# Per-half layer-norm statistics in the output and embedding loops, and an earlier low-part split of the first embedding tile

A Trainium2 kernel in raw Bass, reviewed for correctness before it was run.

## The reference

~~~python
import math
import jax, jax.numpy as jnp
from jax import lax
import numpy as np
D_MODEL = 1024
BATCH = 1
SEQ = 512
DEPTH = 1
CHUNK = 64
PLE_DIM = 256
SG_BLOCK = 128
SG_GROUPS = 4
SG_WIDTH = 512
SG_GROUP_CH = SG_WIDTH // SG_GROUPS
SB_HEADS = 8
SB_HEAD_DIM = 64
SB_WIDTH = SB_HEADS * SB_HEAD_DIM
SB_QBLOCK = 128
IN_SIZES = (SG_WIDTH, SG_WIDTH, SB_WIDTH, SB_WIDTH, SB_WIDTH, D_MODEL, D_MODEL)
IN_PROJ_WIDTH = 2 * SG_WIDTH + 3 * SB_WIDTH + 2 * D_MODEL
IN_SPLITS = (SG_WIDTH, 2 * SG_WIDTH, 2 * SG_WIDTH + SB_WIDTH, 2 * SG_WIDTH + 2 * SB_WIDTH,
             2 * SG_WIDTH + 3 * SB_WIDTH, 2 * SG_WIDTH + 3 * SB_WIDTH + D_MODEL)
N_EXPERTS = 64
N_GROUPS = 8
TOPK_GROUPS = 4
TOP_K = 8
EXPERT_FF = 256
SHARED_FF = 256
ROUTED_SCALE = 2.5
MOE_BLOCK = 128
LN_EPS = 1e-5
DEEPNORM_ALPHA = (2.0 * DEPTH) ** 0.25
DEEPNORM_BETA = (8.0 * DEPTH) ** -0.25
kernel_name = "hybrid_sgmlp_stickbreak_moe_deepnorm"
def layer_norm(x, g, b):
    xf = x.astype(jnp.float32)
    mu = jnp.mean(xf, axis=-1, keepdims=True)
    xc = xf - mu
    var = jnp.mean(jnp.square(xc), axis=-1, keepdims=True)
    y = xc * lax.rsqrt(var + LN_EPS)
    return (y * g.astype(jnp.float32) + b.astype(jnp.float32)).astype(x.dtype)
def spatial_gating(u, v, ln_g, ln_b, w_s, b_s):
    bsz, seq, _ = u.shape
    nb = seq // SG_BLOCK
    v = layer_norm(v, ln_g, ln_b).reshape(bsz, nb, SG_BLOCK, SG_GROUPS, SG_GROUP_CH)
    pos = jnp.arange(SG_BLOCK)
    mask = (pos[None, :] // CHUNK) <= (pos[:, None] // CHUNK)
    w = jnp.where(mask[None], w_s, jnp.zeros_like(w_s))
    s = jnp.einsum('gij,bnjgc->bnigc', w, v) + b_s.T[None, None, :, :, None]
    return u * s.reshape(bsz, seq, SG_WIDTH)
def stick_breaking_attention(q, k, v):
    bsz, seq, _, _ = q.shape
    q = q.transpose(0, 2, 1, 3)
    k = k.transpose(0, 2, 1, 3)
    v = v.transpose(0, 2, 1, 3)
    scale = 1.0 / math.sqrt(SB_HEAD_DIM)
    outs = []
    for blk in range(seq // SB_QBLOCK):
        lo = blk * SB_QBLOCK
        hi = lo + SB_QBLOCK
        z = jnp.einsum('bhqd,bhkd->bhqk', q[:, :, lo:hi], k[:, :, :hi]).astype(jnp.float32) * scale
        t_idx = lo + jnp.arange(SB_QBLOCK)[:, None]
        s_idx = jnp.arange(hi)[None, :]
        causal = s_idx < t_idx
        log_1m = jnp.where(causal, jax.nn.log_sigmoid(-z), 0.0)
        tail = lax.cumsum(log_1m, axis=3, reverse=True) - log_1m
        a = jnp.where(causal, jnp.exp(jax.nn.log_sigmoid(z) + tail), 0.0)
        outs.append(jnp.einsum('bhqk,bhkd->bhqd', a.astype(v.dtype), v[:, :, :hi]))
    o = jnp.concatenate(outs, axis=2)
    return o.transpose(0, 2, 1, 3).reshape(bsz, seq, SB_WIDTH)
def moe_ffn(x, router_w, router_bias, w_gate, w_up, w_down, sh_gate, sh_up, sh_down):
    bsz, seq, dm = x.shape
    n_tok = bsz * seq
    xf = x.reshape(n_tok, dm)
    scores = jax.nn.sigmoid((xf @ router_w).astype(jnp.float32))
    sel = scores + router_bias.astype(jnp.float32)
    grp = jnp.sum(lax.top_k(sel.reshape(n_tok, N_GROUPS, N_EXPERTS // N_GROUPS), 2)[0], axis=-1)
    _, gidx = lax.top_k(grp, TOPK_GROUPS)
    gmask = jnp.any(gidx[:, :, None] == jnp.arange(N_GROUPS)[None, None, :], axis=1)
    emask = jnp.repeat(gmask, N_EXPERTS // N_GROUPS, axis=1)
    _, eidx = lax.top_k(jnp.where(emask, sel, -jnp.inf), TOP_K)
    wsel = jnp.take_along_axis(scores, eidx, axis=1)
    wsel = wsel / jnp.sum(wsel, axis=-1, keepdims=True) * ROUTED_SCALE
    n_assign = n_tok * TOP_K
    flat_e = eidx.reshape(n_assign).astype(jnp.int32)
    flat_tok = jnp.repeat(jnp.arange(n_tok, dtype=jnp.int32), TOP_K)
    flat_w = wsel.reshape(n_assign)
    order = jnp.argsort(flat_e)
    sorted_e = flat_e[order]
    counts = jnp.bincount(flat_e, length=N_EXPERTS).astype(jnp.int32)
    starts = jnp.cumsum(counts) - counts
    padded = (counts + MOE_BLOCK - 1) // MOE_BLOCK * MOE_BLOCK
    pad_ends = jnp.cumsum(padded)
    pad_starts = pad_ends - padded
    dest = pad_starts[sorted_e] + jnp.arange(n_assign, dtype=jnp.int32) - starts[sorted_e]
    n_blocks = n_assign // MOE_BLOCK + N_EXPERTS
    n_rows = n_blocks * MOE_BLOCK
    row_tok = jnp.full((n_rows,), n_tok, jnp.int32).at[dest].set(flat_tok[order])
    row_w = jnp.zeros((n_rows,), jnp.float32).at[dest].set(flat_w[order])
    block_e = jnp.minimum(jnp.searchsorted(pad_ends, jnp.arange(n_blocks, dtype=jnp.int32) * MOE_BLOCK,
                                           side='right'), N_EXPERTS - 1)
    x_pad = jnp.concatenate([xf, jnp.zeros((1, dm), xf.dtype)], axis=0)
    def expert_block(args):
        tok, e = args
        xb = x_pad[tok]
        hb = jax.nn.silu(xb @ w_gate[e]) * (xb @ w_up[e])
        return hb @ w_down[e]
    yb = lax.map(expert_block, (row_tok.reshape(n_blocks, MOE_BLOCK), block_e))
    yb = yb.reshape(n_rows, dm) * row_w[:, None].astype(yb.dtype)
    routed = jax.ops.segment_sum(yb, row_tok, num_segments=n_tok + 1)[:n_tok]
    shared = (jax.nn.silu(xf @ sh_gate) * (xf @ sh_up)) @ sh_down
    return (routed + shared).reshape(bsz, seq, dm)
def setup_inputs(seed: int = 0) -> dict:
    key = jax.random.key(seed)
    ks = jax.random.split(key, 26)
    L = DEPTH
    D = D_MODEL
    def nrm(k, shape, scale):
        return jax.random.normal(k, shape, jnp.float32) * scale
    return {
        "x": nrm(ks[0], (BATCH, SEQ, D), 1.0),
        "p": nrm(ks[1], (DEPTH, BATCH, SEQ, PLE_DIM), 1.0),
        "ln_in_g": 1.0 + nrm(ks[2], (D,), 0.02),
        "ln_in_b": nrm(ks[3], (D,), 0.02),
        "w_in": nrm(ks[4], (L, D, IN_PROJ_WIDTH), D ** -0.5),
        "sg_ln_g": 1.0 + nrm(ks[5], (L, SG_WIDTH), 0.02),
        "sg_ln_b": nrm(ks[6], (L, SG_WIDTH), 0.02),
        "sg_w_s": nrm(ks[7], (L, SG_GROUPS, SG_BLOCK, SG_BLOCK), SG_BLOCK ** -0.5),
        "sg_b_s": 1.0 + nrm(ks[8], (L, SG_GROUPS, SG_BLOCK), 0.1),
        "w_branch_a": nrm(ks[9], (L, SG_WIDTH, D), SG_WIDTH ** -0.5),
        "w_branch_b": nrm(ks[10], (L, SB_WIDTH, D), SB_WIDTH ** -0.5),
        "w_out": nrm(ks[11], (L, D, D), D ** -0.5 * DEEPNORM_BETA),
        "ln1_g": 1.0 + nrm(ks[12], (L, D), 0.02),
        "ln1_b": nrm(ks[13], (L, D), 0.02),
        "router_w": nrm(ks[14], (L, D, N_EXPERTS), D ** -0.5),
        "router_bias": nrm(ks[15], (L, N_EXPERTS), 0.01),
        "moe_w_gate": nrm(ks[16], (L, N_EXPERTS, D, EXPERT_FF), D ** -0.5),
        "moe_w_up": nrm(ks[17], (L, N_EXPERTS, D, EXPERT_FF), D ** -0.5),
        "moe_w_down": nrm(ks[18], (L, N_EXPERTS, EXPERT_FF, D), EXPERT_FF ** -0.5 * DEEPNORM_BETA),
        "sh_w_gate": nrm(ks[19], (L, D, SHARED_FF), D ** -0.5),
        "sh_w_up": nrm(ks[20], (L, D, SHARED_FF), D ** -0.5),
        "sh_w_down": nrm(ks[21], (L, SHARED_FF, D), SHARED_FF ** -0.5 * DEEPNORM_BETA),
        "ple_w_proj": nrm(ks[22], (L, PLE_DIM, D), PLE_DIM ** -0.5 * DEEPNORM_BETA),
        "ple_w_gate": nrm(ks[23], (L, D, D), D ** -0.5),
        "ln2_g": 1.0 + nrm(ks[24], (L, D), 0.02),
        "ln2_b": nrm(ks[25], (L, D), 0.02),
    }
def reference(x, p, ln_in_g, ln_in_b, w_in, sg_ln_g, sg_ln_b, sg_w_s, sg_b_s, w_branch_a, w_branch_b,
              w_out, ln1_g, ln1_b, router_w, router_bias, moe_w_gate, moe_w_up, moe_w_down,
              sh_w_gate, sh_w_up, sh_w_down, ple_w_proj, ple_w_gate, ln2_g, ln2_b):
    bsz, seq, _ = x.shape
    h = layer_norm(x, ln_in_g, ln_in_b)
    for i in range(DEPTH):
        proj = h @ w_in[i]
        u, v_sg, q, k, v_sb, g_a, g_b = jnp.split(proj, IN_SPLITS, axis=-1)
        y_a = spatial_gating(jax.nn.gelu(u), jax.nn.gelu(v_sg), sg_ln_g[i], sg_ln_b[i], sg_w_s[i], sg_b_s[i])
        y_b = stick_breaking_attention(q.reshape(bsz, seq, SB_HEADS, SB_HEAD_DIM),
                                       k.reshape(bsz, seq, SB_HEADS, SB_HEAD_DIM),
                                       v_sb.reshape(bsz, seq, SB_HEADS, SB_HEAD_DIM))
        merged = jax.nn.sigmoid(g_a) * (y_a @ w_branch_a[i]) + jax.nn.sigmoid(g_b) * (y_b @ w_branch_b[i])
        h = layer_norm(DEEPNORM_ALPHA * h + merged @ w_out[i], ln1_g[i], ln1_b[i])
        r = DEEPNORM_ALPHA * h + moe_ffn(h, router_w[i], router_bias[i], moe_w_gate[i], moe_w_up[i],
                                         moe_w_down[i], sh_w_gate[i], sh_w_up[i], sh_w_down[i])
        r = r + jax.nn.sigmoid(r @ ple_w_gate[i]) * (p[i] @ ple_w_proj[i])
        h = layer_norm(r, ln2_g[i], ln2_b[i])
    return h
_drawn_inputs = setup_inputs
def setup_inputs(seed=0):
    import zlib
    import numpy as np
    out = dict(_drawn_inputs(seed))
    spreads = {}
    factors = {'sg_ln_g': 3.49, 'sg_ln_b': 3.434, 'ln2_g': 2.854, 'ln2_b': 2.807}
    for name, (base, spread) in spreads.items():
        noise = np.random.default_rng([zlib.crc32(name.encode()), seed]).standard_normal(out[name].shape)
        drawn = base * np.exp(spread * noise) if base else spread * noise
        out[name] = __import__('jax').numpy.asarray(drawn.astype(out[name].dtype))
    for name, factor in factors.items():
        out[name] = (out[name] * factor).astype(out[name].dtype)
    return out
~~~

## The kernel before

This version passed the check below.

Parts that the change does not touch are left out, as marked.

~~~python
from contextlib import ExitStack
import concourse.bass as bass
from concourse import mybir
P = 128
D = 1024
SEQ = 512
NT = SEQ // P
KD = D // P
SG = 512
SGG = 4
HEADS = 8
HD = 64
NE = 64
NGRP = 8
FF = 256
PLE = 256
LN_EPS = 1e-5
ALPHA = 2.0 ** 0.25
ROUTED_SCALE = 2.5
SLOTS = 96
FAR = 4096.0
HC = 2048
NSPLIT = 4
NRAW = 2
DENSE_PIECES = 26
# ... lines 26 to 30 left out
ALU = mybir.AluOpType
ACT = mybir.ActivationFunctionType
AX = mybir.AxisListType.X
KB = 1024
class Memory:
    def __init__(self, nc, base, cap):
# ... lines 37 to 71 left out
        self.slots = at("slots", [P, SEQ + P], F32, 202.75)
        self.stats = at("stats", [P, NT, 2, 6], F32, 205.25)
        self.mv = at("mv", [P, NT, 2], F32, 205.5)
        self.rstd = at("rstd", [P, NT, 1], F32, 205.625)
        self.nmr = at("nmr", [P, NT, 1], F32, 205.75)
# ... lines 77 to 91 left out
        self.ties = at("ties", [P, NT, NGRP, NGRP], F32, 194.5)
        self.rank = at("rank", [P, NT, NGRP], F32, 195.5)
        self.top8 = at("top8", [P, NT, 8], F32, 195.75)
        self.rest = at("rest", [P, NT, NE], F32, 196)
        self.pick_bf = at("pick_bf", [P, NT, NE], BF16, 197)
        self.den = at("den", [P, NT], F32, 197.5)
        self.logit = at("logit", [P, SEQ], F32, 198)
        self.slot_of = at("slot_of", [P, NT, NE], F32, 176)
        self.tags = at("tags", [P, NT, NE, 6], BF16, 177)
        self.found = at("found", [P, NE, 2], F32, 180)
        self.get_idx = [at(f"get_idx{i}", [P, 1], U32, 180.5 + i * 0.0625) for i in range(4)]
        self.put_idx = [at(f"put_idx{i}", [P, 1], U32, 180.75 + i * 0.0625) for i in range(2)]
        self.gu_raw = at("gu_raw", [P, 4, HC], F32, 112)
        self.dn_raw = at("dn_raw", [P, 2, HC], F32, 184)
        self.dn_hi = at("dn_hi", [P, 2, HC], F32R, 0)
        self.dn_lo = at("dn_lo", [P, 2, HC], F32R, 160)
        self.xg = [at(f"xg{i}", [P, D], F32, 144 + 4 * i) for i in range(4)]
        self.xgT_hi = at("xgT_hi", [P, 2, KD * cap], F32R, 80)
        self.xgT_lo = at("xgT_lo", [P, 2, KD * cap], F32R, 88)
        self.silu = at("silu", [P, 2, FF], F32, 96)
        self.h = at("h_ff", [P, 2, FF], F32, 98)
        self.hT_hi = at("hT_hi", [P, 2, 2 * cap], F32R, 100)
        self.hT_lo = at("hT_lo", [P, 2, 2 * cap], F32R, 181)
        self.y = [at(f"y{i}", [P, D], F32, 102 + 4 * i) for i in range(2)]
        self.onehot = at("onehot", [P, 2, NT, cap], BF16, 182.5)
        self.p = at("p_rows", [P, NT, PLE], F32, 112)
        self.pT = at("pT", [P, 2, SEQ], F32, 116)
        self.p_w = at("p_w", [P, HC], F32, 120)
        self.gate_out = at("gate_out", [P, 2, 512], F32, 112)
        self.pp = at("pp", [P, NT, D], F32, 0)
        self.x_odd = [at(f"x_odd{i}", [P, 2, D], F32, kib) for i, kib in enumerate((144, 176))]
        self.ple_raw = [at(f"ple_raw{i}", [P, HC], F32, kib)[:] for i, kib in enumerate((128, 136, 184, 192))]
def set_constants(nc, m, pool, base_set, constants_set):
    nc.gpsimd.memset(m.ident[:], 0.0).then_inc(base_set, 1)
    nc.gpsimd.memset(m.ident_bf[:], 0.0).then_inc(base_set, 1)
    nc.gpsimd.memset(m.future_bf[:], 0.0).then_inc(base_set, 1)
    nc.gpsimd.memset(m.earlier_bf[:], 1.0).then_inc(base_set, 1)
    nc.gpsimd.memset(m.ones_bf[:], 1.0).then_inc(base_set, 1)
    nc.gpsimd.memset(m.lower_grp[:], 1.0).then_inc(base_set, 1)
    nc.gpsimd.memset(m.eps[:], LN_EPS).then_inc(base_set, 1)
    pool.wait_ge(base_set, 7)
    for eye in (m.ident, m.ident_bf):
        nc.gpsimd.affine_select(out=eye[:], in_=eye[:], compare_op=ALU.not_equal, fill=1.0, base=0,
                                pattern=[[-1, P]], channel_multiplier=1)
    nc.gpsimd.affine_select(out=m.future_bf[:], in_=m.future_bf[:], compare_op=ALU.is_gt, fill=-1e30,
                            base=0, pattern=[[-1, P]], channel_multiplier=1)
    nc.gpsimd.affine_select(out=m.earlier_bf[:], in_=m.earlier_bf[:], compare_op=ALU.is_gt, fill=0.0,
                            base=0, pattern=[[1, P]], channel_multiplier=-1)
    nc.gpsimd.affine_select(out=m.lower_grp[:], in_=m.lower_grp[:], compare_op=ALU.is_gt, fill=0.0,
                            base=0, pattern=[[1, NGRP], [-1, NGRP]], channel_multiplier=0).then_inc(constants_set, 1)
    nc.gpsimd.iota(m.slots[:], pattern=[[1, SEQ + P]], base=0, channel_multiplier=0,
                   allow_small_or_imprecise_dtypes=True)
def deviation(nc, m, t):
    return nc.scalar.activation(m.rstd[:, t], m.mv[:, t, 1:2], ACT.Sqrt, bias=m.eps[:])
def scale_and_shift(nc, m, chained, t):
    chained(nc.vector.reciprocal(m.rstd[:, t], m.rstd[:, t]))
    return nc.vector.scalar_tensor_tensor(out=m.nmr[:, t], in0=m.mv[:, t, 0:1], scalar=-1.0, in1=m.rstd[:, t],
                                          op0=ALU.mult, op1=ALU.mult)
class NormSemaphores:
    def __init__(self, nc, ctx):
        def sem(name):
            return ctx.enter_context(nc.semaphore(f"norm_{name}"))
        self.rows_in = [sem(f"rows_in{t}") for t in range(NT)]
        self.affine_in, self.rows_out = sem("affine_in"), sem("rows_out")
        self.moments, self.rooted, self.stats_done = sem("moments"), sem("rooted"), sem("stats_done")
        self.scaled, self.gained, self.normed, self.turned = sem("scaled"), sem("gained"), sem("normed"), sem("turned")
        self.hi_done, self.lo_done, self.chain = sem("hi_done"), sem("lo_done"), sem("chain")
        self.norms = 0
        self.links = 0
class RowNorm:
    def __init__(self, nc, m, ps, s, banks=(0,)):
        self.nc, self.m, self.ps, self.s, self.banks = nc, m, ps, s, banks
        self.before = s.norms * NT
        self.affine_count = 32 * (s.norms + 1)
        s.norms += 1
    def load_affine(self, sp, gain, bias):
        sp.dma_start(self.m.ln_g[:], gain.partition_broadcast(P)).then_inc(self.s.affine_in, 16)
        sp.dma_start(self.m.ln_b[:], bias.partition_broadcast(P)).then_inc(self.s.affine_in, 16)
    def store(self, sp, t, rows):
        sp.wait_ge(self.s.normed, self.before + t + 1)
        sp.dma_start(rows[t * P:(t + 1) * P, :], self.m.x[:, t]).then_inc(self.s.rows_out, 16)
    def stored(self, sp):
        sp.wait_ge(self.s.rows_out, 16 * (self.before + NT))
    def chained(self, dve, ins):
        self.s.links += 1
        ins.then_inc(self.s.chain, 1)
        dve.wait_ge(self.s.chain, self.s.links)
    def statistics(self, dve, t):
        nc, m = self.nc, self.m
        nc.vector.bn_stats(m.stats[:, t, 0], m.x[:, t, 0:512])
        self.chained(dve, nc.vector.bn_stats(m.stats[:, t, 1], m.x[:, t, 512:D]))
        nc.vector.bn_aggr(m.mv[:, t], m.stats[:, t]).then_inc(self.s.moments, 1)
    def deviate(self, act, t):
        act.wait_ge(self.s.moments, self.before + t + 1)
        deviation(self.nc, self.m, t).then_inc(self.s.rooted, 1)
    def finish(self, dve, t):
        dve.wait_ge(self.s.rooted, self.before + t + 1)
        scale_and_shift(self.nc, self.m, lambda ins: self.chained(dve, ins), t).then_inc(self.s.stats_done, 1)
    def centre(self, act, t):
        m = self.m
        act.wait_ge(self.s.stats_done, self.before + t + 1)
        self.nc.scalar.activation(m.x[:, t], m.x[:, t], ACT.Identity, bias=m.nmr[:, t],
                                  scale=m.rstd[:, t]).then_inc(self.s.scaled, 1)
    def gain(self, dve, t):
        m = self.m
        if t == 0:
            dve.wait_ge(self.s.affine_in, self.affine_count)
        dve.wait_ge(self.s.scaled, self.before + t + 1)
        self.nc.vector.tensor_tensor(m.x[:, t], m.x[:, t], m.ln_g[:], ALU.mult).then_inc(self.s.gained, 1)
    def shift(self, pool, t):
        m = self.m
        if t == 0:
            pool.wait_ge(self.s.affine_in, self.affine_count)
        pool.wait_ge(self.s.gained, self.before + t + 1)
        self.nc.gpsimd.tensor_tensor(m.x[:, t], m.x[:, t], m.ln_b[:], ALU.add).then_inc(self.s.normed, 1)
    def finish_on_vector(self, dve, t):
        nc, m, s, count = self.nc, self.m, self.s, self.before + t + 1
        if t == 0:
            dve.wait_ge(s.affine_in, self.affine_count)
        dve.wait_ge(s.moments, count)
        nc.vector.scalar_tensor_tensor(out=m.x[:, t], in0=m.x[:, t], scalar=m.mv[:, t, 0:1], in1=m.ln_g[:],
                                       op0=ALU.subtract, op1=ALU.mult).then_inc(s.scaled, 1)
        dve.wait_ge(s.rooted, count)
        nc.vector.reciprocal(m.rstd[:, t], m.rstd[:, t]).then_inc(s.stats_done, 1)
        dve.wait_ge(s.scaled, count)
        dve.wait_ge(s.stats_done, count)
        if t:
            dve.wait_ge(s.normed, count - 1)
        dve.sem_inc(s.gained, 1)
        nc.vector.scalar_tensor_tensor(out=m.x[:, t], in0=m.x[:, t], scalar=m.rstd[:, t], in1=m.ln_b[:],
                                       op0=ALU.mult, op1=ALU.add).then_inc(s.normed, 1)
    def view(self, t):
        b = self.banks[t % len(self.banks)]
        return self.ps[:, b:b + 2].rearrange("p b (k n) -> p (b k) n", n=P)
    def turn(self, pe, t):
        b = self.banks[t % len(self.banks)]
        pe.wait_ge(self.s.normed, self.before + t + 1)
        if t >= len(self.banks):
            pe.wait_ge(self.s.lo_done, self.before + t + 1 - len(self.banks))
        for k in range(KD):
            last = self.nc.tensor.transpose(self.ps[:, b + k // 4, (k % 4) * P:(k % 4 + 1) * P],
                                            self.m.x[:, t, k::KD], self.m.ident[:])
        last.then_inc(self.s.turned, 1)
    def high_part(self, act, t):
        act.wait_ge(self.s.turned, self.before + t + 1)
        self.nc.scalar.activation(self.m.act_hi[:, :, t * P:(t + 1) * P], self.view(t),
                                  ACT.Copy).then_inc(self.s.hi_done, 1)
    def low_part(self, dve, t):
        m = self.m
        dve.wait_ge(self.s.hi_done, self.before + t + 1)
        self.nc.vector.tensor_tensor(m.act_lo[:, :, t * P:(t + 1) * P], self.view(t),
                                     m.act_hi[:, :, t * P:(t + 1) * P].bitcast(F32),
                                     ALU.subtract).then_inc(self.s.lo_done, 1)
def dense_pieces(a):
    def columns(w, k, c, half):
        rows = k // 2
        return w.rearrange("(p k) n -> p k n", p=P)[:, half * rows:(half + 1) * rows, c * 512:(c + 1) * 512]
    w_in, w_a, w_b, w_out = a["w_in"][0], a["w_branch_a"][0], a["w_branch_b"][0], a["w_out"][0]
    pieces = []
    for c in range(5):
        pieces += [columns(w_in, KD, c, 0), columns(w_in, KD, c, 1)]
    for c, w in ((0, w_a), (1, w_a), (2, w_b), (3, w_b)):
        pieces += [columns(w_in, KD, 5 + c, 0), columns(w_in, KD, 5 + c, 1)]
        pieces.append(w.rearrange("(p k) n -> p k n", p=P)[:, :, (c % 2) * 512:(c % 2 + 1) * 512])
    for c in range(2):
        pieces += [columns(w_out, KD, c, 0), columns(w_out, KD, c, 1)]
    assert len(pieces) == DENSE_PIECES
    for half in range(2):
        pieces.append(tuple(a[name][0].rearrange("(p k) n -> p k n", p=P)[:, 4 * half:4 * half + 4]
                            for name in ("sh_w_gate", "sh_w_up")))
    return pieces
class WeightRing:
    def __init__(self, nc, m, ctx, tag, pieces, raw):
        self.nc, self.m, self.pieces, self.raw = nc, m, pieces, raw
        self.slots = len(raw)
        self.loaded = [ctx.enter_context(nc.semaphore(f"{tag}_loaded{i}")) for i in range(self.slots)]
        self.hi_split = ctx.enter_context(nc.semaphore(f"{tag}_hi_split"))
        self.lo_split = ctx.enter_context(nc.semaphore(f"{tag}_lo_split"))
        self.freed = {}
# ... lines 271 to 314 left out
class FirstExperts:
    def __init__(self, nc, m, ctx, a, acc_odd_dram):
        def sem(name):
            return ctx.enter_context(nc.semaphore(f"moe_{name}"))
# ... lines 319 to 338 left out
class MergedTurn:
    BANKS = (3, 5)
    def __init__(self, nc, m, ps, ctx):
        self.nc, self.m, self.ps = nc, m, ps
        self.turned, self.hi_done, self.lo_done, self.rows_in = (
            ctx.enter_context(nc.semaphore(f"merged_{n}")) for n in ("turned", "hi_done", "lo_done", "rows_in"))
# ... lines 345 to 355 left out
    def high_part(self, act, t):
        act.wait_ge(self.turned, t + 1)
        self.nc.scalar.activation(self.m.act_hi[:, :, t * P:(t + 1) * P], self.view(t), ACT.Copy).then_inc(self.hi_done, 1)
    def low_part(self, dve, t):
        dve.wait_ge(self.hi_done, t + 1)
        self.nc.vector.tensor_tensor(self.m.act_lo[:, :, t * P:(t + 1) * P], self.view(t),
                                     self.m.act_hi[:, :, t * P:(t + 1) * P].bitcast(F32),
                                     ALU.subtract).then_inc(self.lo_done, 1)
def mix_block(nc, m, ps, norm_semaphores, a, h0, ring, merged_turn):
    MAIN, SIDE, Z, TURN, YB = (0, 1), 2, (3, 4), (5, 6), 7
    NA = NT * HEADS
    with ExitStack() as ctx:
        def sem(name):
            return ctx.enter_context(nc.semaphore(f"mix_{name}"))
# ... lines 370 to 389 left out
        SPLIT_AFTER_STEP = {13: (14,), 15: (15,), 16: (16,), 29: (17,), 31: (18, 19)}
        SPLIT_AFTER_GATE = {10: (20,), 11: (21,), 12: (22,)}
# ... lines 392 to 672 left out
        def _(dve):
# ... lines 674 to 678 left out
            for t in range(NT):
                dve.wait_ge(norm_semaphores.rows_in[t], 16)
                norm.statistics(dve, t)
                norm.finish(dve, t)
                if t >= 1:
                    norm.gain(dve, t - 1)
            norm.gain(dve, NT - 1)
            norm.low_part(dve, 0)
            ring.split_lo(dve, 0)
            norm.low_part(dve, 1)
            ring.split_lo(dve, 1)
            norm.low_part(dve, 2)
            norm.low_part(dve, 3)
            for i in range(2, 6):
                ring.split_lo(dve, i)
# ... lines 694 to 696 left out
            for t in range(NT):
                v = m.merged[:, t, SG:2 * SG]
                dve.wait_ge(gelu_out, 4 + t + 1)
                chained(nc.vector.bn_stats(m.stats[:, t, 0], v))
                nc.vector.bn_aggr(m.mv[:, t], m.stats[:, t, 0:1]).then_inc(v_moments, 1)
                if t >= 2:
                    ring.split_lo(dve, 4 + t)
# ... lines 704 to 786 left out
            for g in range(8, 16):
                merge(g)
                for i in SPLIT_AFTER_GATE.get(g, ()):
                    ring.split_lo(dve, i)
                if g == 14:
                    ring.split_lo(dve, 23)
                    merged_turn.low_part(dve, 0)
            merged_turn.low_part(dve, 1)
def out_block(nc, m, ps, norm_semaphores, a, h0, h1, ring, merged_turn, routing, early):
    MAIN = (2, 7)
    FIRST = DENSE_PIECES - 4
    with ExitStack() as ctx:
        def sem(name):
            return ctx.enter_context(nc.semaphore(f"out_{name}"))
        summed, added = sem("summed"), sem("added")
        for half in range(2):
            ring.freed[FIRST + half], ring.freed[FIRST + 2 + half] = (summed, 2 * NT - 1), (summed, 2 * NT)
        norm = RowNorm(nc, m, ps, norm_semaphores, banks=(0,))
        block = ctx.enter_context(nc.Block())
        @block.sync
        def _(sp):
            norm.load_affine(sp, a["ln1_g"][0], a["ln1_b"][0])
            routing.load_router(sp)
            early.load_gate_up(sp, Expert(0, 0, 0))
            ring.load(sp, FIRST + 4)
            sp.wait_ge(merged_turn.lo_done, NT)
            early.load_gate_up(sp, Expert(0, 0, 1))
            ring.load(sp, FIRST + 5)
            for t in range(NT):
                norm.store(sp, t, h1)
            norm.stored(sp)
        @block.tensor
        def _(pe):
            for u in range(2 * NT):
                t, c = divmod(u, 2)
                if c == 0:
                    pe.wait_ge(merged_turn.lo_done, t + 1)
                if u >= 2:
                    pe.wait_ge(added, u - 1)
                for kk in range(KD):
                    i = FIRST + 2 * c + kk // 4
                    if t == 0 and kk % 4 == 0:
                        ring.ready(pe, i)
                    last = product3(nc, ps[:, MAIN[u % 2]], m.act_hi[:, kk, t * P:(t + 1) * P],
                                    m.act_lo[:, kk, t * P:(t + 1) * P], ring.hi(i)[:, kk % 4],
                                    ring.lo(i)[:, kk % 4], kk == 0, kk == KD - 1)
                last.then_inc(summed, 1)
                if c == 1:
                    if t + 2 < NT:
                        merged_turn.turn(pe, t + 2)
                    if t >= 1:
                        norm.turn(pe, t - 1)
            pe.wait_ge(norm_semaphores.lo_done, norm.before + 1)
            routing.gate_up(pe, 0)
            norm.turn(pe, NT - 1)
        @block.scalar
        def _(act):
            ring.split_hi(act, FIRST + 2)
            ring.split_hi(act, FIRST + 3)
            for t in range(NT):
                if t + 2 < NT:
                    merged_turn.high_part(act, t + 2)
                if t == NT - 1:
                    routing.split_router_high(act)
                    ring.split_hi(act, FIRST + 4)
                    ring.split_hi(act, FIRST + 5)
                if t >= 1:
                    norm.high_part(act, t - 1)
                norm.deviate(act, t)
                if t < NT - 1:
                    norm.centre(act, t)
            norm.high_part(act, NT - 1)
        @block.vector
        def _(dve):
            ring.split_lo(dve, FIRST + 2)
            ring.split_lo(dve, FIRST + 3)
            dve.wait_ge(merged_turn.rows_in, 16 * NT)
            for t in range(NT):
                for c in range(2):
                    u = 2 * t + c
                    if u == 2 * NT - 1:
                        routing.split_router_low(dve)
                        ring.split_lo(dve, FIRST + 4)
                    dve.wait_ge(summed, u + 1)
                    row = m.x[:, t, c * 512:(c + 1) * 512]
                    last = nc.vector.scalar_tensor_tensor(out=row, in0=row, scalar=ALPHA, in1=ps[:, MAIN[u % 2]],
                                                          op0=ALU.mult, op1=ALU.add).then_inc(added, 1)
                dve.wait_ge(added, 2 * t + 2)
                norm.statistics(dve, t)
                if t + 2 < NT:
                    merged_turn.low_part(dve, t + 2)
                if t == NT - 1:
                    norm.finish_on_vector(dve, t)
                else:
                    norm.finish(dve, t)
                if t >= 1:
                    norm.low_part(dve, t - 1)
                if t < NT - 1:
                    norm.gain(dve, t)
            norm.low_part(dve, NT - 1)
        @block.gpsimd
        def _(pool):
            for t in range(NT - 1):
                norm.shift(pool, t)
                if t == 1:
                    early.clear(pool, 0)
                    early.store_zeros(pool)
            pool.wait_ge(ring.lo_split, FIRST + 5)
            ring.split_lo(pool, FIRST + 5, nc.gpsimd)
class Routing:
    LOGIT, SCORE, MAIN, POS, ALL = 0, 3, (5, 2, 1, 0), 6, 7
    TURN, SUM = (4, 3), (5, 1)
    GU_PIECE = DENSE_PIECES
    def __init__(self, nc, m, ps, ctx, a, ring, acc_dram, acc_odd_dram):
        def sem(name):
            return ctx.enter_context(nc.semaphore(f"route_{name}"))
        self.nc, self.m, self.ps, self.a, self.ring = nc, m, ps, a, ring
        self.acc, self.acc_odd = acc_dram, acc_odd_dram
        self.router_in, self.down_in = sem("router_in"), sem("down_in")
        self.router_hi, self.router_split, self.logits, self.logits_out, self.logits_turned, self.scored = (
            sem("router_hi"), sem("router_split"), sem("logits"), sem("logits_out"), sem("logits_turned"), sem("scored"))
        self.picked, self.counted, self.peak_ready = sem("picked"), sem("counted"), sem("peak_ready")
        self.gu_sum, self.silu_out, self.h_ready = sem("gu_sum"), sem("silu_out"), sem("h_ready")
        self.turned, self.hT_ready, self.summed, self.acc_ready = (sem("turned"), sem("hT_ready"), sem("summed"),
                                                                   sem("acc_ready"))
        self.chain, self.index_base, self.rows_out = sem("chain"), sem("index_base"), sem("rows_out")
        self.links = 0
    def load_router(self, sp):
        m, a = self.m, self.a
        sp.dma_start(m.router[:], a["router_w"][0].rearrange("(p k) n -> p k n", p=P)).then_inc(self.router_in, 16)
        sp.dma_start(m.r_bias[:], a["router_bias"][0].partition_broadcast(P)).then_inc(self.router_in, 16)
    def load_down(self, sp):
        sp.dma_start(self.m.sh_down[:], self.a["sh_w_down"][0].rearrange("(p j) n -> p (j n)", p=P)) \
          .then_inc(self.down_in, 16)
    def set_tags(self, pool):
        nc, m = self.nc, self.m
        for t in range(NT):
            nc.gpsimd.memset(m.tags[:, t, :, 0:1], float(t * P))
            nc.gpsimd.iota(m.tags[:, t, :, 1:2], pattern=[[0, NE], [0, 1]], base=0, channel_multiplier=1,
                           allow_small_or_imprecise_dtypes=True)
            last = nc.gpsimd.memset(m.tags[:, t, :, 2:3], -FAR)
        last.then_inc(self.index_base, 1)
    def score(self, pe):
        nc, m, ps = self.nc, self.m, self.ps
        pe.wait_ge(self.router_split, 1)
        for k in range(KD):
            last = product3(nc, ps[0:NE, self.LOGIT], m.r_hi[:, k], m.r_lo[:, k], m.act_hi[:, k], m.act_lo[:, k],
                            k == 0, k == KD - 1)
        last.then_inc(self.logits, 1)
    def turn_scores(self, pe):
        nc, m, ps = self.nc, self.m, self.ps
        pe.wait_ge(self.logits_out, 1)
        for t in range(NT):
            last = nc.tensor.transpose(ps[:, self.SCORE, t * NE:(t + 1) * NE], m.logit[0:NE, t * P:(t + 1) * P],
                                       m.ident[0:NE, 0:NE])
        last.then_inc(self.logits_turned, 1)
    def gate_up(self, pe, t):
        nc, m, ps, ring = self.nc, self.m, self.ps, self.ring
        if self.MAIN[t] == self.LOGIT:
            pe.wait_ge(self.logits_out, 1)
        for kk in range(KD):
            i = self.GU_PIECE + kk // 4
            if t == 0 and kk % 4 == 0:
                ring.ready(pe, i)
            last = product3(nc, ps[:, self.MAIN[t]], m.act_hi[:, kk, t * P:(t + 1) * P],
                            m.act_lo[:, kk, t * P:(t + 1) * P], ring.hi(i)[:, kk % 4],
                            ring.lo(i)[:, kk % 4], kk == 0, kk == KD - 1)
        last.then_inc(self.gu_sum, 1)
    def count(self, pe):
        nc, m, ps = self.nc, self.m, self.ps
        pe.wait_ge(self.picked, 1)
        for t in range(NT):
            for o in range(t + 1):
                nc.tensor.matmul(ps[:, self.POS, t * NE:(t + 1) * NE], m.ones_bf[:] if o < t else m.earlier_bf[:],
                                 m.pick_bf[:, o], start=(o == 0), stop=(o == t))
        for o in range(NT):
# ... lines 963 to 1095 left out
def experts_block(nc, m, ps, a, h1, acc_dram, acc_odd_dram, CAP, early, routing, embedding):
    GU, HT, XT, Y, TAGS = (0, 1), 2, 3, 5, 7
    LEAD = 2
    LEAD4 = 4
    ROUNDS = -(-SEQ // CAP)
    QUADS = NE // 4
    ZEROS = (0, NT)
    w_down = a["moe_w_down"][0]
    with ExitStack() as ctx:
        def sem(name):
            return ctx.enter_context(nc.semaphore(f"moe_{name}"))
# ... lines 1107 to 1498 left out
class Embedding:
    MAIN, TURN, PT = (0, 1), (3, 5), (2, 7)
    def __init__(self, nc, m, ps, ctx, norm_semaphores, a, acc_dram, acc_odd_dram, out):
        def sem(name):
            return ctx.enter_context(nc.semaphore(f"ple_{name}"))
# ... lines 1504 to 1511 left out
        self.row_sum, self.turned, self.hi_done, self.lo_done = (sem("row_sum"), sem("turned"), sem("hi_done"),
                                                                 sem("lo_done"))
        self.summed, self.gate_ready, self.gate_used, self.added = (sem("summed"), sem("gate_ready"),
                                                                    sem("gate_used"), sem("added"))
    def begin(self):
        self.norm = RowNorm(self.nc, self.m, self.ps, self.norm_semaphores)
# ... lines 1518 to 1555 left out
            b = self.TURN[t % 2]
            for k in range(KD):
                last = nc.tensor.transpose(ps[:, b + k // 4, (k % 4) * P:(k % 4 + 1) * P], m.x[:, t, k::KD], m.ident[:])
            last.then_inc(self.turned, 1)
        pe.wait_ge(self.p_in, 16)
        for t in range(NT):
            if t >= 2:
                pe.wait_ge(self.pT_ready, t - 1)
            for j in range(2):
                last = nc.tensor.transpose(ps[:, self.PT[t % 2], j * P:(j + 1) * P], m.p[:, t, j::2], m.ident[:])
            last.then_inc(self.p_turned, 1)
        pe.wait_ge(self.pw_in, 16)
        for u in range(2 * NT):
            t, c = divmod(u, 2)
            if c == 0:
                pe.wait_ge(self.pT_ready, t + 1)
            if u >= 2:
                pe.wait_ge(self.p_out, u - 1)
            for j in range(2):
                last = nc.tensor.matmul(ps[:, MAIN[c]], m.pT[:, j, t * P:(t + 1) * P],
                                        m.p_w[:, j * D + c * 512:j * D + (c + 1) * 512],
                                        start=(j == 0), stop=(j == 1))
            last.then_inc(self.p_sum, 1)
            if u == 5:
                turn(0)
        turn(1)
        for u in range(2 * NT):
            t, c = divmod(u, 2)
            if u < 2:
                pe.wait_ge(self.p_out, 2 * NT - 1 + u)
            else:
                pe.wait_ge(self.gate_ready, u - 1)
            if c == 0:
                pe.wait_ge(self.lo_done, t + 1)
            for kk in range(KD):
                i = 2 * c + kk // 4
                if t == 0 and kk % 4 == 0:
                    ring.ready(pe, i)
                last = product3(nc, ps[:, MAIN[c]], m.act_hi[:, kk, t * P:(t + 1) * P],
                                m.act_lo[:, kk, t * P:(t + 1) * P], ring.hi(i)[:, kk % 4],
                                ring.lo(i)[:, kk % 4], kk == 0, kk == KD - 1)
            last.then_inc(self.summed, 1)
            if c == 1 and t + 2 < NT:
                turn(t + 2)
    def scalar(self, act):
        nc, m, ps, ring = self.nc, self.m, self.ps, self.ring
        def high_part(t):
            act.wait_ge(self.turned, t + 1)
            nc.scalar.activation(m.act_hi[:, :, t * P:(t + 1) * P], self.turned_view(t),
                                 ACT.Copy).then_inc(self.hi_done, 1)
        for t in range(NT):
            act.wait_ge(self.p_turned, t + 1)
            nc.scalar.activation(m.pT[:, :, t * P:(t + 1) * P],
                                 ps[:, self.PT[t % 2], 0:2 * P].rearrange("p (j n) -> p j n", n=P),
                                 ACT.Copy).then_inc(self.pT_ready, 1)
        ring.split_hi(act, 0)
        ring.split_hi(act, 1)
        high_part(0)
        high_part(1)
        ring.split_hi(act, 2)
        ring.split_hi(act, 3)
        for t in range(NT):
            for u in (2 * t, 2 * t + 1):
                act.wait_ge(self.summed, u + 1)
                if u >= 2:
                    act.wait_ge(self.added, u - 1)
                nc.scalar.activation(m.gate_out[:, u % 2], ps[:, self.MAIN[u % 2]],
                                     ACT.Sigmoid).then_inc(self.gate_ready, 1)
            if t + 2 < NT:
                high_part(t + 2)
            self.norm.deviate(act, t)
            if t < NT - 1:
                self.norm.centre(act, t)
    def vector(self, dve):
        nc, m, ps, ring = self.nc, self.m, self.ps, self.ring
        def low_part(t):
            dve.wait_ge(self.hi_done, t + 1)
            nc.vector.tensor_tensor(m.act_lo[:, :, t * P:(t + 1) * P], self.turned_view(t),
                                    m.act_hi[:, :, t * P:(t + 1) * P].bitcast(F32),
                                    ALU.subtract).then_inc(self.lo_done, 1)
        for t in range(NT):
            for c in range(2):
                dve.wait_ge(self.p_sum, 2 * t + c + 1)
                nc.vector.tensor_copy(m.pp[:, t, c * 512:(c + 1) * 512], ps[:, self.MAIN[c]]).then_inc(self.p_out, 1)
            if t == 2:
                dve.wait_ge(ring.lo_split, 1)
                ring.split_lo(dve, 1)
        low_part(0)
        ring.split_lo(dve, 2)
        low_part(1)
        ring.split_lo(dve, 3)
        for t in range(NT):
            for c in range(2):
                u = 2 * t + c
                cols = slice(c * 512, (c + 1) * 512)
                dve.wait_ge(self.gate_ready, u + 1)
                nc.vector.tensor_tensor(m.gate_out[:, c], m.gate_out[:, c], m.pp[:, t, cols],
                                        ALU.mult).then_inc(self.gate_used, 1)
                dve.wait_ge(self.gate_used, u + 1)
                nc.vector.tensor_tensor(m.x[:, t, cols], m.x[:, t, cols], m.gate_out[:, c],
                                        ALU.add).then_inc(self.added, 1)
            dve.wait_ge(self.added, 2 * t + 2)
            self.norm.statistics(dve, t)
            if t + 2 < NT:
                low_part(t + 2)
            if t == NT - 1:
                self.norm.finish_on_vector(dve, t)
            else:
                self.norm.finish(dve, t)
                self.norm.gain(dve, t)
def encoder_block(nc, a, out, CAP=SLOTS):
    h0 = nc.dram_tensor("h0_rows", [SEQ, D], F32, kind="Internal").ap()
    h1 = nc.dram_tensor("h1_rows", [SEQ, D], F32, kind="Internal").ap()
    acc_dram = nc.dram_tensor("residual_rows", [SEQ, D], F32, kind="Internal").ap()
    acc_odd_dram = nc.dram_tensor("odd_rows", [SEQ, D], F32, kind="Internal").ap()
    m = Memory(nc, (nc.sbuf_base + 31) // 32 * 32, CAP)
    with ExitStack() as ctx:
        ps = ctx.enter_context(nc.psum_tensor("ps", [P, 8, 512], F32))
        norm = NormSemaphores(nc, ctx)
        ring = WeightRing(nc, m, ctx, "dense", dense_pieces(a), [m.raw[:, i] for i in range(NRAW)])
        merged_turn = MergedTurn(nc, m, ps, ctx)
        early = FirstExperts(nc, m, ctx, a, acc_odd_dram)
        routing = Routing(nc, m, ps, ctx, a, ring, acc_dram, acc_odd_dram)
        embedding = Embedding(nc, m, ps, ctx, norm, a, acc_dram, acc_odd_dram, out[0])
        mix_block(nc, m, ps, norm, a, h0, ring, merged_turn)
        out_block(nc, m, ps, norm, a, h0, h1, ring, merged_turn, routing, early)
        experts_block(nc, m, ps, a, h1, acc_dram, acc_odd_dram, CAP, early, routing, embedding)
_INS = ["x", "p", "ln_in_g", "ln_in_b", "w_in", "sg_ln_g", "sg_ln_b", "sg_w_s", "sg_b_s", "w_branch_a", "w_branch_b",
        "w_out", "ln1_g", "ln1_b", "router_w", "router_bias", "moe_w_gate", "moe_w_up", "moe_w_down", "sh_w_gate",
        "sh_w_up", "sh_w_down", "ple_w_proj", "ple_w_gate", "ln2_g", "ln2_b"]
def kernel(**inputs):
    import numpy as _np
    import concourse.bacc as _bacc
    from concourse import mybir as _mybir
    from concourse.bass_utils import run_bass_kernel_spmd as _run
    nc = _bacc.Bacc("TRN2", target_bir_lowering=False, num_devices=1)
    arrays, args = {}, {}
    for name in _INS:
        v = _np.ascontiguousarray(inputs[name])
        arrays[f"in_{name}"] = v
        args[name] = nc.dram_tensor(f"in_{name}", v.shape, _mybir.dt.from_np(v.dtype), kind="ExternalInput").ap()
    out = nc.dram_tensor("out_h", [1, SEQ, D], F32, kind="ExternalOutput").ap()
    encoder_block(nc, args, out)
    r = _run(nc, [arrays], core_ids=[0])
    return r.results[0]["out_h"]
~~~

## The change

The row statistics of a 1024-wide tile are built from two 512-wide `bn_stats` calls. The change issues each call as soon as its half of the row has been summed, so VectorE works on the first half while TensorE still produces the second. In the embedding phase, the low-part subtraction of the first transposed tile moves ahead of the last pair of `pp` copies. This uses idle VectorE time and lets the gate matmuls find their operands ready sooner.

~~~diff
--- before.py
+++ after.py
@@ -175,13 +175,17 @@
     def chained(self, dve, ins):
         self.s.links += 1
         ins.then_inc(self.s.chain, 1)
         dve.wait_ge(self.s.chain, self.s.links)
+    def half_statistics(self, dve, t, c):
+        nc, m = self.nc, self.m
+        stats = nc.vector.bn_stats(m.stats[:, t, c], m.x[:, t, c * 512:(c + 1) * 512])
+        if c == 1:
+            self.chained(dve, stats)
+            nc.vector.bn_aggr(m.mv[:, t], m.stats[:, t]).then_inc(self.s.moments, 1)
     def statistics(self, dve, t):
-        nc, m = self.nc, self.m
-        nc.vector.bn_stats(m.stats[:, t, 0], m.x[:, t, 0:512])
-        self.chained(dve, nc.vector.bn_stats(m.stats[:, t, 1], m.x[:, t, 512:D]))
-        nc.vector.bn_aggr(m.mv[:, t], m.stats[:, t]).then_inc(self.s.moments, 1)
+        self.half_statistics(dve, t, 0)
+        self.half_statistics(dve, t, 1)
     def deviate(self, act, t):
         act.wait_ge(self.s.moments, self.before + t + 1)
         deviation(self.nc, self.m, t).then_inc(self.s.rooted, 1)
     def finish(self, dve, t):
@@ -870,10 +874,10 @@
                     dve.wait_ge(summed, u + 1)
                     row = m.x[:, t, c * 512:(c + 1) * 512]
                     last = nc.vector.scalar_tensor_tensor(out=row, in0=row, scalar=ALPHA, in1=ps[:, MAIN[u % 2]],
                                                           op0=ALU.mult, op1=ALU.add).then_inc(added, 1)
-                dve.wait_ge(added, 2 * t + 2)
-                norm.statistics(dve, t)
+                    dve.wait_ge(added, u + 1)
+                    norm.half_statistics(dve, t, c)
                 if t + 2 < NT:
                     merged_turn.low_part(dve, t + 2)
                 if t == NT - 1:
                     norm.finish_on_vector(dve, t)
@@ -1639,9 +1643,9 @@
                 nc.vector.tensor_copy(m.pp[:, t, c * 512:(c + 1) * 512], ps[:, self.MAIN[c]]).then_inc(self.p_out, 1)
             if t == 2:
                 dve.wait_ge(ring.lo_split, 1)
                 ring.split_lo(dve, 1)
-        low_part(0)
+                low_part(0)
         ring.split_lo(dve, 2)
         low_part(1)
         ring.split_lo(dve, 3)
         for t in range(NT):
@@ -1653,10 +1657,10 @@
                                         ALU.mult).then_inc(self.gate_used, 1)
                 dve.wait_ge(self.gate_used, u + 1)
                 nc.vector.tensor_tensor(m.x[:, t, cols], m.x[:, t, cols], m.gate_out[:, c],
                                         ALU.add).then_inc(self.added, 1)
-            dve.wait_ge(self.added, 2 * t + 2)
-            self.norm.statistics(dve, t)
+                dve.wait_ge(self.added, u + 1)
+                self.norm.half_statistics(dve, t, c)
             if t + 2 < NT:
                 low_part(t + 2)
             if t == NT - 1:
                 self.norm.finish_on_vector(dve, t)
~~~

## The check

The check is the build for the chip, then a run in the instruction-level simulator with its race detector on. The run must end, and the outputs must be finite and agree with the reference within bounds. The ways it can end:

A. it passes
B. a data race: two accesses to the same memory (SBUF, PSUM or DRAM) that nothing orders, a PSUM bank conflict among them
C. a semaphore race: a wait that different increments can meet, or an increment or clear that is not ordered with a wait and can change what the wait sees
D. deadlock or hang: instructions wait on each other for ever, whether the build finds the cycle, the simulator stops, or the run times out
E. NaN or inf turns up in an output or on the way
F. wrong values: finite, but they differ from the reference by more than the check allows
G. a read of memory that was never written or still holds another tile's data, or an access out of bounds
H. the build refuses the kernel: no space, an operand or instruction that the hardware rules do not allow, or a check of the builder such as low-precision accumulation
I. the chip stops the program with an error

## The review, before the run

**Low part of tile 0 in `Embedding.vector` (deadlock).** This is the riskiest edit, because VectorE now blocks on `hi_done >= 1` before it copies p-products 6 and 7.
- When `t == 2` reaches its `if`, VectorE has issued copies for u = 0..5, so `p_out` reaches 6.
- TensorE needs only `p_out >= 4` for u = 5, then runs `turn(0)`, which gives `turned` = 1. VectorE's old copy of u = 6 already had to wait for TensorE to pass `turn(0)`, so whatever that helper waits on is no new dependency.
- ScalarE reaches `high_part(0)` after four `pT` copies and `split_hi` 0 and 1. The `pT` copies need only the p transposes, which precede every p matmul. `ring.split_lo(dve, 1)` already stood just before the new call and needs that high split.
- `high_part(0)` then needs only `turned >= 1`. Nothing on this path needs `p_out` of 7 or 8, so no cycle closes.
- After `low_part(0)`, VectorE copies u = 6 and 7. TensorE's `p_out` waits there are `p_out >= 5` and `>= 6`, both already met. The gate loop's first waits, 7 and 8, come later.

**PSUM in that window.** `turn(0)` fills banks 3 and 4, which `low_part(0)` reads after ScalarE's `hi_done`. TensorE meanwhile writes banks 0 and 1 for u = 6 and 7, then banks 5 and 6 for `turn(1)`. ScalarE's `high_part(1)` reads 5 and 6. No bank has two engines.

**SBUF in that window.** The only newly possible overlap is the `act_lo` write against TensorE reading `pT` (116–120 KiB) and `p_w` (120–128 KiB) for u = 6 and 7. The address of `act_lo` is not shown, so this place deserves the least trust.
- `gate_out` at 112–116 is written while `act_lo` is live, so that range is excluded.
- `early.load_gate_up` runs in `out_block` while `act_lo` is being filled and read. If it fills `gu_raw` at 112–144, as its name suggests, `act_lo` cannot lie there.
- `pp` at 0–16 is live alongside `act_lo` as well.
- Older expert readers on TensorE precede `turn(0)` in program order, and `hi_done` carries that order to VectorE.

`lo_done` still counts tiles in order 0, 1, 2, 3.

**`half_statistics`.** With c = 0 it issues a plain `bn_stats` into `stats[:, t, 0]`. With c = 1 it chains the second `bn_stats` and then issues `bn_aggr`. The chain wait covers the first half too, because VectorE executes in order; the old code relied on the same fact. The link count is unchanged at one per tile for statistics, and construction order still puts it before the link in `finish`. `moments` still rises once per tile. The wrapper `statistics`, used in `mix_block`, emits the same instructions: c = 1 slices 512:1024, which is `512:D`.

**`out_block`.** `added` rises once per u, only on VectorE. `dve.wait_ge(added, u + 1)` guards each half's read after write: for t = 3, the waits are 7 and 8. The intervening c = 1 sum writes the other 512 columns of `m.x`. The router and ring splits before u = 7 touch neither `stats` nor that row. TensorE's `added >= u - 1` bank release is unchanged.

**`Embedding` main loop.** `u` is set inside the c loop, and `added` follows the in-place add, so the wait for u + 1 matches. ScalarE's `gate_out` reuse wait, `added >= u - 1`, is unaffected. `finish_on_vector` still waits `moments` before overwriting `x`.

**Other checks.**
- Indentation puts both new call pairs inside the c loops, and `low_part(0)` runs once, under `if t == 2`.
- No shape, dtype or operand changes; `bn_aggr` reads two fully written six-word records.
- Arithmetic and operand order are the same, so values do not move.
- No semaphore gains a new incrementing engine.

Chances: A 93%, B 2.5%, C 0.5%, D 2%, E 0.3%, F 0.8%, G 0.4%, H 0.4%, I 0.1%.

Forecast: A.

## The result

The version passed the check.

## Which parts matter

Each of these was run through the same check:

- the change without its part at lines 874 to 875 (from `dve.wait_ge(added, 2 * t + 2)`) of the kernel before: passed the check
- the change without its part at lines 1657 to 1658 (from `dve.wait_ge(self.added, 2 * t + 2)`) of the kernel before: passed the check

## Why

The full version passed, so no part of it raises a race or a hang under this check. Two further runs, one without the `out_block` part and one without the part in the embedding gate loop, passed as well. The moved `low_part(0)` and the rewritten `half_statistics` were in all three runs, and neither was tested by leaving it out.

**The moved `low_part(0)`.** In code order, VectorE copies products u = 0 to 5, runs `ring.split_lo(dve, 1)`, then stops in `low_part(0)` at `dve.wait_ge(self.hi_done, t + 1)`. The copies of u = 6 and 7 come later.
- ScalarE raises `hi_done` in `high_part(0)`, after `act.wait_ge(self.turned, t + 1)`.
- TensorE raises `turned` in `turn(0)`, directly after u = 5, whose own wait is `pe.wait_ge(self.p_out, u - 1)`, that is `p_out >= 4`.
- VectorE has already brought `p_out` to 6, so the printed part of the chain ends at a count that is already met.
- TensorE's later `p_out` waits for u = 6 and 7 ask for 5 and 6, also met.

The old order had the same dependency on `turn(0)`: the copy of u = 6 waits `p_sum >= 7`, and TensorE raises that only after the turn.

A small slip would close the cycle. Under `if t == 0`, `p_out` would stand at 2. TensorE would wait at u = 4 for `p_out >= 3`, which only VectorE's later copy of u = 2 could give. VectorE would be waiting for `hi_done`, and ScalarE for the turn that follows u = 5. This was not run.

**Banks in that window.** `turn(0)` fills banks 3 and 4, which `low_part(0)` reads after ScalarE has finished with them. TensorE writes banks 0 and 1 for the remaining products, after the `p_out` waits, and banks 5 and 6 for the next turn. ScalarE's second high part reads 5 and 6.

**Statistics per half.** In the two rewritten loops, each `bn_stats` now follows `dve.wait_ge(added, u + 1)`, or `self.added` in the embedding. `added` rises once per u, on the sum that wrote exactly the 512 columns about to be read. The wait is needed because the Trainium skill's VectorE page says that program order on VectorE does not make a read after a write safe.

Two slips lie close.
- Dropping the wait would leave the read unordered with the sum just issued; not run.
- Keeping the old count `2 * t + 2` inside the c loop would make VectorE wait, at c = 0, for an increment carried by its own c = 1 sum further down; it would hang. Not run.

**The aggregate.** `bn_aggr` reads both halves. Only the c = 1 `bn_stats` is chained, as before, and the c = 0 one precedes it on the same engine. In the two rewritten loops, the c = 1 wait on `added` also lies between them. `stats` has its own place for each t and c, so tile t + 1 overwrites nothing of tile t. `moments` still rises once per tile, so `deviate` counts as before.

**Numbers.** The operands, slices and order of arithmetic within each row are the same, so values do not move.

**Not settled.** The address of `act_lo`, the opening lines of the embedding's `turn`, and the bodies of `split_hi` and `split_lo` are in lines left out. That `act_lo` is free while TensorE still reads `pT` and `p_w` rests on the pass and on inference. No run shows whether the change saves time.

## On a chip

By the Trainium skill's VectorE page, a statistic read too early on the same engine can be stale on silicon; the code's `added` and `chain` waits cover the new reads, and the shown bank numbers and semaphore waits keep engines apart in the moved window. No chip run is shown, so neither a clean run there nor any gain in time is established.

## The review in hindsight

The review was right. The deciding step was counting `p_out` through the moved call: "TensorE needs only `p_out >= 4` for u = 5, then runs `turn(0)`", against the 6 that VectorE has reached. It also saw that the old copy of u = 6 already had to wait for TensorE to pass `turn(0)`. That disposes of whatever the helper waits on without its opening lines being visible.

Matching `added >= u + 1` to one increment per u closed the statistics edits. Naming the address of `act_lo` as the least trusted place was sound: the memory map as printed leaves it out, and the review offered only indirect evidence, marked as such.

One small gap: it closed same-engine order for `bn_aggr` by in-order execution and the old code's precedent. In the rewritten loops it could also have pointed to the c = 1 wait on `added`, which stands between the two `bn_stats` calls.

## What to carry to other kernels

When a blocking call moves earlier in one engine's stream, write down the semaphore counts that engine has produced at the new place, and follow the wait back through the other engines until every count is already met. When one wait is split into per-half waits, recompute each count for the trip it now stands in: a total kept from the whole tile can wait on the engine's own later increment. Keep a wait between a VectorE write and a VectorE read of the same bytes, since program order alone does not make it safe on trn2.
